# A change to a kernel

A Trainium2 kernel in raw Bass. Each change is traced through the code before it is run; then its result is given, and at the end why.

## The inputs

From the reference program:

~~~python
D_MODEL = 1024
BATCH = 1
SEQ = 128
DEPTH = 2
DEC_BATCH = 1
DEC_SEQ = 512
PAST_LEN = 128
GRID_W = 64
N_BRANCH = 4
BR_W = 256
MLA_H = 4
MLA_NOPE = 64
MLA_ROPE = 32
MLA_V = 64
MLA_Q_LORA = 256
MLA_KV_LORA = 128
GDN_H = 4
GDN_DK = 64
GDN_DV = 64
GDN_CHUNK = 64
SHORT_K = 3
HY_W = 256
HY_BANDS = 16
HY_EMB = 1 + 2 * HY_BANDS
HY_FH = 64
HY_SLOW_DECAY = math.log(1e-2) / 1.5
HY_FAST_DECAY = math.log(1e-2) / 0.3
DA_H = 4
DA_DK = 32
DA_DV = 64
D_FF = 4 * D_MODEL
ROPE_BASE = 10000.0
Q_BLOCK = 128
EPS = 1e-6
IN_SPLITS = (MLA_Q_LORA, MLA_KV_LORA, MLA_ROPE,
             GDN_H * GDN_DK, GDN_H * GDN_DK, GDN_H * GDN_DV, GDN_H * GDN_DV, 2 * GDN_H, 2 * GDN_H,
             3 * HY_W,
             DA_H * 2 * DA_DK, DA_H * 2 * DA_DK, DA_H * DA_DV,
             N_BRANCH * D_MODEL)
kernel_name = 'hybrid_diffusion_prefix_trunk'
~~~

The reference program's inputs, by name, type and shape:

~~~text
x_prompt: float32 [1, 128, 1024]
x_sample: float32 [1, 512, 1024]
cache_mla_ckv: float32 [1, 2, 128, 128]
cache_mla_kpe: float32 [1, 2, 128, 32]
cache_diff_k: float32 [1, 2, 128, 4, 2, 32]
cache_diff_v: float32 [1, 2, 128, 4, 64]
state_gdn: float32 [1, 2, 2, 4, 64, 64]
c: float32 [1, 1024]
c_ctx: float32 [1024]
w_ada: float32 [2, 1024, 6144]
b_ada: float32 [2, 6144]
norm_mix_w: float32 [2, 1024]
norm_mlp_w: float32 [2, 1024]
w_in: float32 [2, 1024, 7088]
mla_q_norm_w: float32 [2, 256]
mla_w_uq: float32 [2, 256, 384]
mla_kv_norm_w: float32 [2, 128]
mla_w_ukv: float32 [2, 128, 512]
gdn_conv_w: float32 [2, 3, 768]
gdn_a_log: float32 [2, 2, 4]
gdn_dt_bias: float32 [2, 2, 4]
gdn_norm_w: float32 [2, 64]
hy_conv_w: float32 [2, 3, 768]
hy_conv_b: float32 [2, 768]
hy_f_w1: float32 [2, 33, 64]
hy_f_b1: float32 [2, 64]
hy_f_w2: float32 [2, 64, 64]
hy_f_b2: float32 [2, 64]
hy_f_w3: float32 [2, 64, 512]
hy_f_freq: float32 [2, 64]
hy_d: float32 [2, 256]
da_lq1: float32 [2, 32]
da_lk1: float32 [2, 32]
da_lq2: float32 [2, 32]
da_lk2: float32 [2, 32]
da_norm_w: float32 [2, 64]
w_branch: float32 [2, 4, 256, 1024]
w_out: float32 [2, 1024, 1024]
mlp_w1: float32 [2, 1024, 4096]
mlp_w2: float32 [2, 4096, 1024]
final_norm_w: float32 [1024]
~~~

## The kernel

This version passes the check below. Parts that the changes do not touch are left out, as marked.

~~~python
import math
from contextlib import ExitStack
import numpy as np
import concourse.bass as bass
from concourse import mybir
F32 = mybir.dt.float32
F32R = mybir.dt.float32r
ALU = mybir.AluOpType
ACT = mybir.ActivationFunctionType
AX = mybir.AxisListType
P = 128
D = 1024
KC = D // P
DEPTH = 2
LAT, CTX = 512, 128
T = LAT + CTX
NT = T // P
SEGS = ((0, LAT), (LAT, T))
HALF = T // 2
# ... lines 20 to 24 left out
RING = 4
N_EARLY, N_LATE = 16, 32
N_ADA = N_EARLY + N_LATE
N_WIN, N_GATE, N_OUT = 24, 32, 8
GROUPS = 4
N_GROUP = 2 * KC + N_EARLY // GROUPS
# ... lines 31 to 36 left out
B_MLP = B_OUT + N_OUT
N_BLOCKS = B_MLP + GROUPS * N_GROUP
PER_SLOT = N_BLOCKS // RING
def mlp_at(q):
    return B_MLP + q + (q + 2) // 4
# ... lines 42 to 44 left out
W_GATE, W_OUT, W_MLP = N_WIN, N_WIN + N_GATE, N_WIN + N_GATE + N_OUT
CV = LAT + CTX + 2
PAD = CV + 2
# ... lines 48 to 67 left out
QUART = LAT // 2
DFT, DFT_W = layout([("ce", 2 * 2 * QUART), ("co", 2 * 2 * QUART), ("ci", 2 * 2 * QUART), ("csp", 2 * CTX), ("win", NT * 512), ("z", T)])
# ... lines 70 to 76 stand in the diff
        self.sem, self.per_layer, self.base, self.unit = sem, per_layer, base, unit
    def nth(self, l, n):
        return self.sem, (l * self.per_layer + (self.base + n)) * self.unit
class Chain:
    def __init__(self, eng, sem, per_layer):
        self.eng, self.sem, self.per_layer, self.n, self.l = eng, sem, per_layer, 0, 0
    def link(self, ins):
        ins.then_inc(self.sem, 1)
        self.n += 1
        self.eng.wait_ge(self.sem, self.l * self.per_layer + self.n)
def trunk(nc, ins, outs, links):
    ctx = ExitStack()
    with ctx:
        def sb(name, shape):
            return ctx.enter_context(nc.sbuf_tensor(name, shape, F32))
        def signal(name, per_layer, base=0, unit=1):
            return Signal(ctx.enter_context(nc.semaphore(name)), per_layer, base, unit)
        def sbr(name, shape):
            return ctx.enter_context(nc.sbuf_tensor(name, shape, F32R))
        h_high = sbr("h_high", [P, KC, T])
        stage = sb("stage", [P, 2, PAD])
        mod = sb("mod", [P, 48, 2])
        mod_a = sb("mod_a", [P, 2, KC, 2])
        rows_kept = sb("rows_kept", [P, 2, P])
        ab_raw = rows_kept.rearrange("p c n -> p (c n)")[:, 0:NT * 16]
        gt_half = sb("gt_half", [P, KC, 2])
        cond = sb("cond_s", [P, KC, 2])
# ... lines 104 to 109 stand in the diff
        w_proj = sbr("w_proj_high", [P, 2, P])
        x_kept = nc.dram_tensor("x_kept", [P, KC, T], F32, kind="Internal").ap()
        ARENA = 22016
        with ExitStack() as mixer:
            h = mixer.enter_context(nc.sbuf_tensor("h_norm", [P, KC, T], F32))
            arena = mixer.enter_context(nc.sbuf_tensor("arena", [P, ARENA], F32))
            ring = mixer.enter_context(nc.sbuf_tensor("w_ring", [P, RING, 10, P], F32))
            par = mixer.enter_context(nc.sbuf_tensor("par", [P, PAR_W], F32))
            con = mixer.enter_context(nc.sbuf_tensor("con", [P, CON_W], F32))
            bout = mixer.enter_context(nc.sbuf_tensor("bout", [P, 4, 2, T], F32))
        FLOW = ARENA - 3 * KC * T - 4 * KC * P
        h_low = sbr("h_low", [P, KC, T])
        z_high = sbr("z_high", [P, KC, T])
        z_low = sbr("z_low", [P, KC, T])
        flow = sb("flow", [P, FLOW])
        w_high = sbr("w_high", [P, 2, KC, P])
        w_low = sbr("w_low", [P, 2, KC, P])
        x = sb("x_res", [P, KC, T])
        W_END = ARENA - KC * T
        ring_low = sbr("w_ring_low", [P, RING, 10, P])
# ... lines 130 to 135 stand in the diff
            a, w = PAR[name]
            return par[rows, a:a + w]
        def c_(name, rows=slice(0, P)):
            a, w = CON[name]
            return con[rows, a:a + w]
# ... lines 141 to 157 left out
        dft = cv(DFT_W)
# ... lines 159 to 172 left out
        def table(name):
            a, w = DFT[name]
            return dft[:, a:a + w]
        ce, co, ci = (table(n).rearrange("p (k c f) -> p k c f", k=2, c=2) for n in ("ce", "co", "ci"))
# ... lines 177 to 182 stand in the diff
        hspec = dft[:, at_win:at_win + 2048].rearrange("p (f s c n) -> p f s c n", f=2, s=2, c=2)
# ... lines 184 to 251 left out
        hid_sq = tg
# ... lines 253 to 257 left out
        ring_in = [signal(f"ring_in{j}", PER_SLOT, N_EARLY // RING, 16) for j in range(RING)]
# ... lines 259 to 264 stand in the diff
        mod_ready = signal("mod_ready", 2)
        residual = signal("residual_added", 40, 1)
        x_squared = signal("x_squared", 16)
# ... lines 268 to 276 stand in the diff
        filt_arg = signal("filt_arg", 2)
# ... lines 278 to 380 left out
        gate_act = signal("gate_act", N_GATE)
# ... lines 382 to 393 stand in the diff
        hid_ready = signal("hid_ready", 32)
# ... lines 395 to 398 left out
# ... lines 399 to 404 stand in the diff
            return psA[:, 0:2, :] if f == 0 else psD[:, 1].rearrange("p (b n) -> p b n", b=2)
# ... lines 406 to 434 left out
        def late_at(b, i):
            return psD[:, b, 960 + 2 * i:962 + 2 * i]
        def dense_banks(b):
# ... lines 438 to 443 stand in the diff
        block = ctx.enter_context(nc.Block())
        @block.sync
        def _(sp):
            sp.dma_start(cond[:], ins["cond"]).then_inc(cond_in.sem, 16)
            sp.dma_start(con[:, 0:CON_FIRST], ins["const"][:, 0:CON_FIRST]).then_inc(const_in.sem, 16)
# ... lines 449 to 479 left out
        def _(pool):
# ... lines 481 to 487 left out
            def low_part(l, n, slot, more=0):
                pool.wait_ge(w_high_in.sem, l * N_SPLIT + more + (n + 1))
                g.tensor_tensor(w_low[:, n % 2], ring[:, slot, 0:KC, :], w_high[:, n % 2].bitcast(F32),
                                ALU.subtract).then_inc(w_low_in.sem, 1)
            def projection_low(l, i):
                pool.wait_ge(*proj_high_in.nth(l, i + 1))
                at = 2 * i % RING
# ... lines 495 to 506 stand in the diff
# ... lines 507 to 646 left out
        def _(pe):
            mm = nc.tensor.matmul
            def split_part(out, par_, k, w_, x_, first=False, final=False):
                for s in range(2):
                    last = mm(out[:, s, 0:HALF], w_[:, par_, k, :], x_[:, k, s * HALF:(s + 1) * HALF], start=first,
                              stop=final)
                return last
# ... lines 654 to 670 left out
            def landed(l, place, turns=0):
                j = place % RING
                pe.wait_ge(ring_in[j].sem, (l * PER_SLOT + turns + ((N_EARLY + place) // RING + 1)) * 16)
# ... lines 674 to 682 left out
            def first_norm_sum():
                for c in range(KC):
                    pe.wait_ge(*x_squared.nth(0, c + 1))
                    for a, b in SEGS:
# ... lines 687 to 730 stand in the diff
                pe.nop().then_inc(block_done.sem, 1)
            def gate_input_rows(l):
                for part, src in enumerate((h_high, h_low)):
# ... lines 734 to 744 left out
            def hyena(l):
                flat = psA[0:64, 2:4, :].rearrange("p b n -> p (b n)")
                def windowed(tiles):
                    for t in tiles:
                        if t in (2, 3):
# ... lines 750 to 756 stand in the diff
                for a, b in SEGS:
# ... lines 758 to 1353 left out
            def mlp_group(l, g, start=False):
                def early(j):
                    landed(l, early_at(j), g * (N_GROUP // RING))
                    rows_of(psA[:, 1, 0:P], early_at(j) % RING, j, PACK).then_inc(block_done.sem, 1)
                def turn_early(j):
                    if j == PACK - 1:
                        turn_rows(l, psA[:, 0, bass.ds(g * (2 * PACK), 2 * PACK)], N_LATE, PACK, g)
# ... lines 1361 to 1369 stand in the diff
                    else:
                        pe.wait_ge(hid_relu.sem, l * 32 + g * 8 + (j - 1))
                    dense_split(dense_banks(j % 2), j % 2, h_high, h_low, (w_low_in.sem, weights_at(j)))
                    if j % 4 == 1:
                        early(j // 4)
                    if j % 4 == 2:
                        turn_early(j // 4)
                for m in range(KC):
                    pe.wait_ge(w_high_in.sem, weights_at(KC + m))
                    if m < 2:
                        pe.wait_ge(hid_relu.sem, l * 32 + g * 8 + (7 + m))
                    else:
                        pe.wait_ge(residual.sem, l * 40 + g * 8 + (1 + 8 + m - 1))
                    dense_split(dense_banks(m % 2), m % 2, z_high, z_low, (w_low_in.sem, weights_at(KC + m)),
                                (lambda k: (hid_ready.sem, l * 32 + g * 8 + (k + 1))) if m == 0 else None)
                    if m % 4 == 1:
                        early(2 + m // 4)
                    if m % 4 == 2:
                        turn_early(2 + m // 4)
# ... lines 1389 to 1403 left out
            for l in range(DEPTH):
# ... lines 1405 to 1410 left out
                mla(l)
# ... lines 1412 to 1422 stand in the diff
            chain = Chain(act, act_chain.sem, links[1])
            def evac(l, n, dst):
                act.wait_ge(*block_done.nth(l, n + 1))
                a(halves(dst), dense_banks(n % 2)[:, :, 0:HALF], ACT.Copy).then_inc(dense_out.sem, 1)
            def evac_apart(l, n, lat, ctx_):
                act.wait_ge(*block_done.nth(l, n + 1))
                src = dense_banks(n % 2)
                a(lat[:, 0:HALF], src[:, 0, 0:HALF], ACT.Copy)
                a(lat[:, HALF:LAT], src[:, 1, 0:LAT - HALF], ACT.Copy)
                a(ctx_, src[:, 1, LAT - HALF:HALF], ACT.Copy).then_inc(dense_out.sem, 1)
            def win_high(l, n):
                high_part(l, n, n)
# ... lines 1435 to 1442 stand in the diff
                act.wait_ge(ring_in[j].sem, (l * PER_SLOT + turns + ((N_EARLY + place) // RING + 1)) * 16)
                act.wait_ge(block_done.sem, l * N_BLOCKS + turns * RING + (RING + N_EARLY + place - back + 1))
                a(w_high[:, n % 2], ring[:, j, 0:KC, :], ACT.Copy).then_inc(w_high_in.sem, 1)
# ... lines 1446 to 1481 stand in the diff
# ... lines 1482 to 1512 left out
                def square(c):
                    act.wait_ge(*g_silu.nth(l, c + 1))
                    a(rn[:, c], qkv[:, c], ACT.Square).then_inc(qk_sq.sem, 1)
# ... lines 1516 to 1745 left out
            def mlp_high(l, q, g):
                high_part(l, mlp_at(q), W_MLP + q, g * (N_GROUP // RING), 2 if q < 2 else mlp_at(q) - mlp_at(q - 2))
            def mlp_group(l, g, made, at_end=False):
                for q in range(made, 1):
                    mlp_high(l, q, g)
# ... lines 1751 to 1772 stand in the diff
            act.wait_ge(cond_in.sem, 16)
            a(cond_t[:], cond[:], ACT.Tanh, scale=0.5).then_inc(cond_tanh.sem, 1)
# ... lines 1775 to 1786 stand in the diff
# ... lines 1787 to 1789 left out
# ... lines 1790 to 1803 stand in the diff
            v = nc.vector
            chain = Chain(dve, dve_chain.sem, links[0])
            link = chain.link
            def norm_scale(which, name):
                return v.scalar_tensor_tensor(out=mod_a[:, which], in0=mod[:, which * 24 + 8:which * 24 + 16],
# ... lines 1809 to 1836 stand in the diff
                i = n % 6
                if bias is None:
                    link(v.tensor_scalar(dst, st[:, 1:1 + CV], w[:, 3 * i + 1:3 * i + 2], None, ALU.mult))
# ... lines 1840 to 1857 left out
            def hyena(l):
                w, bias = p_("hcw"), p_("hcb")
                r = slice(0, 64)
                flat = psA[0:64, 2:4, :].rearrange("p b n -> p (b n)")[:, 0:T]
                def windowed(tiles):
                    for t in tiles:
# ... lines 1864 to 1866 left out
# ... lines 1867 to 1873 stand in the diff
                        sin_arg(l, 2, flat, p_("hb2", r), r)
# ... lines 1875 to 1880 stand in the diff
# ... lines 1881 to 2309 left out
            def mla(l):
# ... lines 2311 to 2331 left out
                for n in range(4):
                    dve.wait_ge(*d_rot_ps.nth(l, n + 1))
                    dst = (d_q if n < 2 else d_k)[:, n % 2, 0:LAT]
# ... lines 2335 to 2337 left out
                for n in range(5):
                    dve.wait_ge(*rot_ps.nth(l, n + 1))
                    dst = m_q[64:96, n - 1, 0:LAT] if n else kpe[64:96, 0:LAT]
# ... lines 2341 to 2353 left out
            def merge(l):
                for i in range(N_FLOW, N_GATE):
# ... lines 2356 to 2360 left out
                    v.scalar_tensor_tensor(out=halves(mt), in0=halves(tg[:, b]), scalar=1.0, in1=ps, op0=ALU.add, op1=ALU.mult)\
                        .then_inc(proj_used.sem, 1)
                    dve.wait_ge(*proj_used.nth(l, i + 1))
# ... lines 2364 to 2371 stand in the diff
                TAIL = (N_GATE - N_FLOW) // 2
# ... lines 2373 to 2380 left out
                norm_scale(1, "nmlp").then_inc(mod_ready.sem, 1)
                dve.wait_ge(*mod_ready.nth(l, 2))
            def sum_squares(l, c, at_end):
                n = at_end * (KC - 2) + c
# ... lines 2385 to 2391 stand in the diff
                        sum_squares(l, m - 1, 0)
# ... lines 2393 to 2398 stand in the diff
                mlp_group(l, GROUPS - 1, True)
            def mlp_group(l, g, at_end):
                def keep_early(j):
                    dve.wait_ge(block_done.sem,
                                l * N_BLOCKS + g * N_GROUP + (RING + N_EARLY + early_at(j) + 1))
                    keep_rows(psA[:, 1, 0:P], N_LATE)
                for j in range(KC):
                    dve.wait_ge(hid_square.sem, l * 32 + g * 8 + (j + 1))
                    v.tensor_copy(z_high[:, j], hid_sq[:, j % 2]).then_inc(hid_high.sem, 1)
                    dve.wait_ge(hid_high.sem, l * 32 + g * 8 + (j + 1))
                    v.tensor_tensor(z_low[:, j], hid_sq[:, j % 2], z_high[:, j].bitcast(F32), ALU.subtract)\
                        .then_inc(hid_ready.sem, 1)
# ... lines 2411 to 2421 stand in the diff
            v.scalar_tensor_tensor(out=cond_t[:], in0=cond_t[:], scalar=1.0, in1=cond[:], op0=ALU.add, op1=ALU.mult)\
                .then_inc(first_rows_in.sem, 1)
            dve.wait_ge(first_rows_in.sem, 1)
            v.tensor_scalar(cond_pad[:, :, 2 * PACK - 2:2 * PACK], cond_t[:], 0.5, None, ALU.mult).then_inc(residual.sem, 1)
            for i in range(N_EARLY // RING):
                dve.wait_ge(block_done.sem, RING + (i + 1) * RING)
                v.tensor_copy(first_rows[:, i * P:(i + 1) * P], psA[:, i, 0:P]).then_inc(first_rows_in.sem, 1)
# ... lines 2429 to 2439 stand in the diff
                dve.wait_ge(*turned_ps.nth(l, 0))
                link(v.tensor_tensor(mod[:, 0:16], psA[:, 0, 0:32].rearrange("p (m s) -> p m s", s=2),
# ... lines 2442 to 2448 stand in the diff
                mla(l)
# ... lines 2450 to 2459 stand in the diff
        "w_mlp": (DEPTH, GROUPS * 2 * KC, P, KC * P), "par": (DEPTH, P, PAR_W), "dft": (P, DFT_W)}
# ... lines 2461 to 2464 left out
    def put(dst, table, name, value, rows=slice(0, P)):
# ... lines 2466 to 2497 left out
    dft = np.zeros((P, DFT_W), np.float32)
    f = np.arange(QUART)
    halves = {}
    for name, n in (("ce", np.arange(0, LAT, 2)), ("co", np.arange(1, LAT, 2))):
        a = 2 * np.pi * ((n[:, None] * f[None]) % (2 * LAT)) / (2 * LAT)
        halves[name] = np.stack([np.cos(a), np.sin(a)], 1)
# ... lines 2504 to 2529 left out
    con, dft = constants()
# ... lines 2531 to 2596 left out
def build(nc):
    ins = {k: nc.dram_tensor(f"in_{k}", s, F32, kind="ExternalInput").ap() for k, s in SPEC.items()}
    outs = {k: nc.dram_tensor(f"out_{k}", s, F32, kind="ExternalOutput").ap() for k, s in OUTS.items()}
# ... lines 2600 to 2609 left out
    st = r["out_state"].reshape(DEPTH, 2, 64, 2, 2, 64).transpose(0, 3, 4, 1, 2, 5)
# ... lines 2611 to 2614 left out
~~~

## The check

Each version is built for the chip and then run in the instruction-level simulator with its race detector on. The run must end, and the outputs must be finite and agree with the reference within bounds. A version can fail by a data race, a semaphore race, a deadlock, NaN or inf, wrong values, a read of memory that it has not written, or a refusal by the build. The simulator fills memory that was never written with NaN and refuses most reads of bytes that still belong to an earlier tile. The race detector takes semaphore waits and drains, with what follows from them, as order. Queue order serves between TensorE's matmuls and transposes, except in the row-tile case below; on another engine it does not order a compute instruction's write after an earlier compute instruction's read, whatever the distance. It also counts as data races, when nothing orders them, two engines on one PSUM bank and 32-partition quadrant, reads included; two matmuls from different row tiles of one tiling mode into one bank and quadrant; and two Pool instructions in which different Q7 cores both read or both write the same 16 partitions, the cores being counted from each operand's start partition. A wait on an engine's compute instruction covers its earlier compute instructions. Most reads of SBUF or PSUM bytes last written under another tensor's name are refused, padding included.

## Change 1, to the kernel above

~~~diff
--- before.py
+++ after.py
@@ -70,7 +70,7 @@
 TWO_PI_HI = 6.28125
 TWO_PI_LO = 2 * math.pi - TWO_PI_HI
 ROUND = 12582912.0
-DVE_LINKS = 227
+DVE_LINKS = 235
 ACT_LINKS = 7
 class Signal:
     def __init__(self, sem, per_layer, base=0, unit=1):
@@ -104,6 +104,7 @@
         cond_pad = sb("cond_pad", [P, KC, 32 + 2 * (PACK - 1)])
         cond_t = sb("cond_t", [P, KC, 2])
         rs = sb("rs", [P, T])
+        shift_s = sb("shift_of_two_blocks", [P, 2, 2])
         lam_s = sb("lam_s", [P, 72])
         att_s = sb("att_s", [P, 240])
         q_pad_odd = sb("q_pad_odd", [P, 4, P])
@@ -130,6 +131,7 @@
         par_high = sbr("par_reused", [P, PAR_W])
         con_high = sbr("con_reused", [P, CON_W])
         bout_low = sbr("bout_low", [P, 4, 2, T])
+        sqs = bout.rearrange("p b c t -> p (b c) t")
         psD = ctx.enter_context(nc.psum_tensor("ps_dense", [P, 2, 1024], F32))
         psA = ctx.enter_context(nc.psum_tensor("ps_aux", [P, 4, 512], F32))
         def p_(name, rows=slice(0, P)):
@@ -177,6 +179,8 @@
         dcsp = table("csp").rearrange("p (c f) -> p c f", c=2)
         win = table("win").rearrange("p (t c) -> p t c", t=NT)
         zf = table("z")[0:33]
+        at_z = DFT["z"][0]
+        assert at_z + DFT["z"][1] == DFT_W
         at_win = DFT["win"][0]
         v_odd = flat_filt[:, 0:1024].rearrange("p (f c n) -> p f c n", f=2, c=2)
         vspec = flat_filt[:, 1024:2048].rearrange("p (s c n) -> p s c n", s=2, c=2)
@@ -259,6 +263,7 @@
         block_done = signal("block_done", N_BLOCKS, RING + N_EARLY)
         params_in = signal("params_and_tables_in", 2, 0, 16)
         dft_in = signal("dft_in", 1, 0, 16)
+        z_in = signal("filter_positions_in", 1, 0, 16)
         first_rows_in = signal("condition_and_first_rows_in", 0)
         rows_in = signal("modulation_rows_in", N_TURN)
         turned_ps = signal("modulation_turned_ps", N_TURN, N_EARLY // PACK)
@@ -268,9 +273,9 @@
         squares_in = signal("squares_summed", 2 * (KC - 2))
         sumsq_done = signal("sumsq_done", 2)
         rstd_ready = signal("rstd_ready", 2)
-        x_scaled = signal("x_scaled", 16)
-        h_ready = signal("h_ready", 16)
-        h_last = signal("context_columns_shifted", 16)
+        x_scaled = signal("x_and_unscaled_blocks_scaled", KC + 2)
+        h_shifted = signal("first_h_shifted", 0)
+        y_used = signal("unscaled_steps_done", 2 * KC)
         dense_out = signal("dense_out", N_WIN)
         conv_out = signal("conv_out", 12)
         filt_ps = signal("filt_ps", 2 + NT)
@@ -382,12 +387,11 @@
         proj_used = signal("proj_used", N_GATE)
         x_out = signal("x_kept_out", 1, 0, 16)
         x_back = signal("x_back", KC, 0, 16)
-        merged_high = signal("merged_high", KC)
         merged_ready = signal("merged_ready", KC)
         w_high_in = signal("w_high_ready", N_SPLIT)
         w_low_in = signal("w_low_ready", N_SPLIT)
-        h_high_in = signal("h_high_ready", 2 * KC)
-        h_split = signal("h_split", 2 * KC)
+        h_high_in = signal("unscaled_and_h_high_ready", 2 * KC)
+        h_low_in = signal("unscaled_and_h_low_ready", 2 * KC)
         hid_relu = signal("hid_relu", 32)
         hid_square = signal("hid_square", 32)
         hid_high = signal("hid_high", 32)
@@ -399,6 +403,20 @@
         dve_chain = signal("dve_chain", 0)
         act_chain = signal("act_chain", 0)
         held_waits = signal("held_waits", 0)
+        def norm_of(l, which):
+            return 2 * l + which
+        def y_high_of(l, which, c):
+            return h_high_in.nth(norm_of(l, which), c + 1)
+        def y_low_of(l, which, c):
+            return h_low_in.nth(norm_of(l, which), c + 1)
+        def h_high_of(l, which, c):
+            return h_high_in.nth(norm_of(l, which), KC + c + 1)
+        def h_low_of(l, which, c):
+            return h_low_in.nth(norm_of(l, which), KC + c + 1)
+        def y_step(l, which, n):
+            return y_used.nth(norm_of(l, which) - 1, n)
+        def block_scaled(l, which, b):
+            return x_scaled.nth(norm_of(l, which), KC + b + 1)
         def halves(ap):
             return ap.rearrange("p (s n) -> p s n", s=2)
         def spectrum(f):
@@ -438,6 +456,13 @@
             return psD[:, b, :].rearrange("p (s n) -> p s n", s=2)
         def aux_banks(b):
             return psA[:, 2 * b:2 * b + 2, :]
+        def sum_bank(l, which):
+            if l == 0 and which == 0:
+                return psD[:, 0, :]
+            b = 0 if which else 2
+            return psA[:, b:b + 2, :].rearrange("p b n -> p (b n)")
+        def shift_bank(which):
+            return psA[:, 3 if which else 1, 400:404]
         def held(eng, *event):
             eng.wait_ge(*event)
             eng.nop().then_inc(held_waits.sem, 1)
@@ -495,12 +520,17 @@
                 g.tensor_tensor(ring_low[:, at, KC:KC + 2, :], ring[:, at, KC:KC + 2, :], w_proj[:].bitcast(F32), ALU.subtract)\
                     .then_inc(proj_low_in.sem, 1)
             for l in range(DEPTH):
+                if l:
+                    for n in range(2):
+                        low_part(l, n, n)
                 held(pool, *residual.nth(l, 0))
                 held(pool, *block_done.nth(l, 0))
-                pool.dma_start(dft, ins["dft"]).then_inc(dft_in.sem, 16)
-                for n in range(2):
-                    low_part(l, n, n)
-                held(pool, *x_scaled.nth(l, KC))
+                pool.dma_start(zf, ins["dft"][0:33, at_z:DFT_W]).then_inc(z_in.sem, 16)
+                pool.dma_start(dft[:, 0:at_z], ins["dft"][:, 0:at_z]).then_inc(dft_in.sem, 16)
+                if l == 0:
+                    for n in range(2):
+                        low_part(l, n, n)
+                held(pool, *x_scaled.nth(norm_of(l, 0), KC))
                 pool.dma_start(x_kept, x[:]).then_inc(x_out.sem, 16)
                 for n in range(2, 8):
                     low_part(l, n, n % RING)
@@ -687,44 +717,100 @@
                         last = mm(psD[:, 0, a:b], c_("ones"), h[:, c, a:b], start=c == 0, stop=c == KC - 1)
                 last.then_inc(sumsq_done.sem, 1)
             def norm_sum(l, at_end):
+                out = sum_bank(l + at_end, 1 - at_end)
                 pe.wait_ge(*squares_in.nth(l, (1 + at_end) * (KC - 2)))
                 for a, b in SEGS:
-                    mm(psD[:, 0, a:b], c_("ones"), h[:, KC - 2, a:b], start=True, stop=False)
+                    mm(out[:, a:b], c_("ones"), sqs[:, KC - 2, a:b], start=True, stop=False)
                 pe.wait_ge(*x_squared.nth(l, (2 + at_end) * KC))
                 for a, b in SEGS:
-                    last = mm(psD[:, 0, a:b], c_("ones"), h[:, KC - 1, a:b], start=False, stop=True)
+                    last = mm(out[:, a:b], c_("ones"), sqs[:, KC - 1, a:b], start=False, stop=True)
                 last.then_inc(sumsq_done.sem, 1)
             def filter_first(l):
                 pe.wait_ge(const_rest_in.sem, 32)
                 pe.wait_ge(*params_in.nth(l, 1))
-                pe.wait_ge(*dft_in.nth(l, 1))
+                pe.wait_ge(*z_in.nth(l, 1))
                 out = psA[0:64, 2:4, :].rearrange("p b n -> p (b n)")
                 for a, b in SEGS:
                     last = mm(out[:, a:b], p_("w1", slice(0, 33)), zf[:, a:b], start=True, stop=True)
                 last.then_inc(filt_ps.sem, 1)
-            def first_blocks(l, which):
-                n = W_MLP if which else 0
+            def first_blocks():
                 for kk in range(0, KC, 2):
                     for b in range(2):
                         if kk == 0:
-                            if which:
-                                pe.wait_ge(*residual.nth(l, 7 + b))
-                            pe.wait_ge(*w_low_in.nth(l, n + b + 1))
+                            pe.wait_ge(*w_low_in.nth(0, b + 1))
                         for k in (kk, kk + 1):
                             if b == 0:
-                                pe.wait_ge(*h_high_in.nth(l, which * KC + k + 1))
+                                pe.wait_ge(*h_high_of(0, 0, k))
                             split_part(dense_banks(b), b, k, w_high, h_high, k == 0)
                             split_part(dense_banks(b), b, k, w_low, h_high)
                 for b in range(2):
                     for k in range(KC):
                         if b == 0:
-                            pe.wait_ge(*h_split.nth(l, which * KC + k + 1))
-                        if which == 0 and b == 0 and k == 0:
-                            filter_first(l)
+                            pe.wait_ge(*h_low_of(0, 0, k))
+                        if b == 0 and k == 0:
+                            filter_first(0)
                         last = split_part(dense_banks(b), b, k, w_high, h_low, False, k == KC - 1)
                     last.then_inc(block_done.sem, 1)
+            def unscaled_blocks(l, which):
+                n = W_MLP if which else 0
+                pe.wait_ge(*mod_ready.nth(l, 1 + which))
+                for b in range(2):
+                    place = mlp_at(b) if which else b
+                    landed(l, place)
+                    for k in range(KC):
+                        last = mm(shift_bank(which)[:, 2 * b:2 * b + 2], ring[:, place % RING, k, :],
+                                  mod[:, which * 24 + k, 0:2], start=k == 0, stop=k == KC - 1)
+                last.then_inc(y_used.sem, 1)
+                def rest_of_second(k):
+                    if k == 0:
+                        pe.wait_ge(*w_low_in.nth(l, n + 2))
+                    split_part(dense_banks(1), 1, k, w_low, h_high).then_inc(y_used.sem, 1)
+                for k in range(KC):
+                    if k == 2:
+                        norm_sum(l if which else l - 1, 1 - which)
+                    pe.wait_ge(*y_high_of(l, which, k))
+                    for b in range(2):
+                        if k == 0:
+                            pe.wait_ge(*w_high_in.nth(l, n + b + 1))
+                            if not which:
+                                pe.wait_ge(*residual.nth(l - 1, 39 + b))
+                        split_part(dense_banks(b), b, k, w_high, h_high, k == 0)
+                        if b == 0:
+                            if k == 0:
+                                pe.wait_ge(*w_low_in.nth(l, n + 1))
+                            split_part(dense_banks(b), b, k, w_low, h_high)
+                    if k:
+                        rest_of_second(k - 1)
+                rest_of_second(KC - 1)
+                for b in range(2):
+                    for k in range(KC):
+                        if b == 0:
+                            pe.wait_ge(*y_low_of(l, which, k))
+                        last = split_part(dense_banks(b), b, k, w_high, h_low, False, k == KC - 1)
+                        if b == 1 and k < KC - 1:
+                            last.then_inc(y_used.sem, 1)
+                    last.then_inc(block_done.sem, 1)
+                    if b == 0 and not which:
+                        pe.wait_ge(*rstd_ready.nth(l, 1))
+                        filter_first(l)
+            def next_block(l, which, low_ready):
+                out = dense_banks(0)
+                pe.wait_ge(*block_scaled(l, which, 0))
+                for k in range(KC):
+                    pe.wait_ge(*h_high_of(l, which, k))
+                    split_part(out, 0, k, w_high, h_high, k == 0)
+                pe.wait_ge(*low_ready)
+                for k in range(KC):
+                    split_part(out, 0, k, w_low, h_high)
+                for k in range(KC):
+                    pe.wait_ge(*h_low_of(l, which, k))
+                    last = split_part(out, 0, k, w_high, h_low, False, k == KC - 1)
+                last.then_inc(block_done.sem, 1)
             def win_block(l, n):
                 pe.wait_ge(*w_high_in.nth(l, n + 1))
+                if n == 2 and l:
+                    next_block(l, 0, w_low_in.nth(l, n + 1))
+                    return
                 pe.wait_ge(*dense_out.nth(l, n - 1))
                 dense_split(dense_banks(n % 2), n % 2, h_high, h_low, w_low_in.nth(l, n + 1))
             for _ in range(RING):
@@ -750,7 +836,10 @@
                             pe.wait_ge(*filt_out.nth(l, t - 1))
                         mm(psA[:, t % 2 if t < 4 else 2, :], ssin[0:64, t * P:(t + 1) * P], p_("w3", slice(0, 64)), start=True,
                            stop=True).then_inc(filt_ps.sem, 1)
-                first_blocks(l, 0)
+                if l:
+                    unscaled_blocks(l, 0)
+                else:
+                    first_blocks()
                 held(pe, *mod_ready.nth(l, 1))
                 win_block(l, 2)
                 held(pe, *filt_sin.nth(l, 1))
@@ -1361,9 +1450,12 @@
                 def weights_at(j):
                     return l * N_SPLIT + g * (2 * KC) + (W_MLP + j + 1)
                 if start:
-                    first_blocks(l, 1)
+                    unscaled_blocks(l, 1)
                     early(0)
-                for j in range(2 if start else 0, KC):
+                    pe.wait_ge(w_high_in.sem, weights_at(2))
+                    next_block(l, 1, (w_low_in.sem, weights_at(2)))
+                    turn_early(0)
+                for j in range(3 if start else 0, KC):
                     pe.wait_ge(w_high_in.sem, weights_at(j))
                     if j < 2:
                         pe.wait_ge(residual.sem, l * 40 + g * 8 + (1 + 7 + j))
@@ -1412,11 +1504,9 @@
                 attention(l)
                 merge(l)
                 out_proj(l)
-                pe.wait_ge(*mod_ready.nth(l, 2))
-                norm_sum(l, 0)
                 mlp(l)
-                pe.wait_ge(*residual.nth(l, 39))
-                norm_sum(l, 1)
+            pe.wait_ge(*residual.nth(DEPTH - 1, 39))
+            norm_sum(DEPTH - 1, 1)
         @block.scalar
         def _(act):
             a = nc.scalar.activation
@@ -1435,8 +1525,14 @@
             def evac_conv(l, n):
                 if n >= 2:
                     act.wait_ge(*conv_out.nth(l, n - 1))
-                evac_apart(l, n, stage[:, n % 2, 1:1 + LAT], stage[:, n % 2, 3 + LAT:3 + T])
-                if n + 2 < 14:
+                lat, ctx_ = stage[:, n % 2, 1:1 + LAT], stage[:, n % 2, 3 + LAT:3 + T]
+                if l and n < 2:
+                    act.wait_ge(*block_scaled(l, 0, n))
+                    a(lat, lat, ACT.Identity, bias=shift_s[:, n, 0:1])
+                    a(ctx_, ctx_, ACT.Identity, bias=shift_s[:, n, 1:2]).then_inc(dense_out.sem, 1)
+                else:
+                    evac_apart(l, n, lat, ctx_)
+                if n + 2 < 14 and not (l and n == 0):
                     win_high(l, n + 2)
             def high_part(l, place, n, turns=0, back=2):
                 j = place % RING
@@ -1446,36 +1542,48 @@
             def projection_high(l, i):
                 act.wait_ge(*block_done.nth(l, B_GATE + 2 * i))
                 a(w_proj[:], ring[:, 2 * i % RING, KC:KC + 2, :], ACT.Copy).then_inc(proj_high_in.sem, 1)
-            def square(l, c, n):
+            def square(l, c, n, dst=sqs):
                 act.wait_ge(*residual.nth(l, n))
-                a(h[:, c], x[:, c], ACT.Square).then_inc(x_squared.sem, 1)
+                a(dst[:, c], x[:, c], ACT.Square).then_inc(x_squared.sem, 1)
             def squares(l):
+                act.wait_ge(*mod_ready.nth(l, 2))
                 for c in range(KC):
                     if c + 2 < N_OUT:
                         high_part(l, B_OUT + c + 2, W_OUT + c + 2)
+                    if c == KC - 2:
+                        mlp_high(l, 0, 0)
                     if c == KC - 1:
-                        mlp_high(l, 0, 0)
                         nc.scalar.preload_act_table(ACT.Ln)
+                        mlp_high(l, 1, 0)
                     square(l, c, c + 1)
+                    unscaled_high(1, c)
+            def unscaled_high(which, c):
+                for s, (p, q) in enumerate(SEGS):
+                    last = a(h_high[:, c, p:q], x[:, c, p:q], ACT.Identity, scale=mod_a[:, which, c, s:s + 1])
+                last.then_inc(h_high_in.sem, 1)
             def root(l, which):
                 act.wait_ge(*sumsq_done.nth(l, which + 1))
-                chain.link(a(rs[:], psD[:, 0, 0:T], ACT.Ln, scale=1.0 / D, bias=c_("eps")))
+                chain.link(a(rs[:], sum_bank(l, which)[:, 0:T], ACT.Ln, scale=1.0 / D, bias=c_("eps")))
                 a(rs[:], rs[:], ACT.Exp, scale=-0.5).then_inc(rstd_ready.sem, 1)
-                if which:
-                    mlp_high(l, 1, 0)
-            def modulate(l, which):
-                act.wait_ge(*mod_ready.nth(l, 1 + which))
+            def modulate():
                 for c in range(KC):
-                    act.wait_ge(*x_scaled.nth(l, which * KC + c + 1))
-                    a(h[:, c, 0:LAT], h[:, c, 0:LAT], ACT.Identity, scale=mod_a[:, which, c, 0:1],
-                      bias=mod[:, which * 24 + c, 0:1]).then_inc(h_ready.sem, 1)
-                    high_of_h(l, which * KC + c, c)
-                    if which == 0 and c == 0:
-                        win_high(l, 1)
-            def high_of_h(l, n, c):
-                act.wait_ge(*h_ready.nth(l, n + 1))
-                act.wait_ge(*h_last.nth(l, n + 1))
-                a(h_high[:, c], h[:, c], ACT.Copy).then_inc(h_high_in.sem, 1)
+                    act.wait_ge(*h_shifted.nth(0, c + 1))
+                    a(h_high[:, c], h[:, c], ACT.Copy).then_inc(h_high_in.sem, 1 if c else KC + 1)
+                    if c == 0:
+                        win_high(0, 1)
+            def shifted(l, which):
+                for c in range(KC):
+                    act.wait_ge(*x_scaled.nth(norm_of(l, which), c + 1))
+                    act.wait_ge(*y_step(l, which, 1 + c + 1))
+                    for s, (p, q) in enumerate(SEGS):
+                        last = a(h_high[:, c, p:q], sqs[:, c, p:q], ACT.Identity,
+                                 bias=mod[:, which * 24 + c, s:s + 1])
+                    last.then_inc(h_high_in.sem, 1)
+                    if c == 5:
+                        if which:
+                            mlp_high(l, 2, 0)
+                        else:
+                            win_high(l, 2)
             def hyena(l):
                 def sine(n):
                     act.wait_ge(*filt_arg.nth(l, n))
@@ -1751,22 +1859,39 @@
                 for j in range(KC):
                     if j + 1 >= made:
                         mlp_high(l, j + 1, g)
-                    act.wait_ge(block_done.sem, l * N_BLOCKS + g * N_GROUP + (RING + N_EARLY + mlp_at(j) + 1))
-                    if j >= 2:
-                        act.wait_ge(hid_ready.sem, l * 32 + g * 8 + (j - 1))
-                    a(halves(hid_sq[:, j % 2]), dense_banks(j % 2)[:, :, 0:HALF], ACT.Relu).then_inc(hid_relu.sem, 1)
+                    if made and j < 2:
+                        act.wait_ge(*block_scaled(l, 1, j))
+                        for s, (p, q) in enumerate(SEGS):
+                            last = a(hid_sq[:, j, p:q], hid_sq[:, j, p:q], ACT.Relu, bias=shift_s[:, j, s:s + 1])
+                        last.then_inc(hid_relu.sem, 1)
+                    else:
+                        act.wait_ge(block_done.sem, l * N_BLOCKS + g * N_GROUP + (RING + N_EARLY + mlp_at(j) + 1))
+                        if j >= 2:
+                            act.wait_ge(hid_ready.sem, l * 32 + g * 8 + (j - 1))
+                        a(halves(hid_sq[:, j % 2]), dense_banks(j % 2)[:, :, 0:HALF], ACT.Relu).then_inc(hid_relu.sem, 1)
                     act.wait_ge(hid_relu.sem, l * 32 + g * 8 + (j + 1))
                     a(hid_sq[:, j % 2], hid_sq[:, j % 2], ACT.Square).then_inc(hid_square.sem, 1)
                 for m in range(1, KC):
                     mlp_high(l, KC + m, g)
                     if at_end and m >= 2:
                         square(l, m - 2, 8 + g * 8 + m - 1)
-                if at_end:
+                if at_end and l + 1 < DEPTH:
+                    win_high(l + 1, 0)
+                    square(l, KC - 2, 8 + g * 8 + KC - 1)
+                    nc.scalar.preload_act_table(ACT.Ln)
+                    act.wait_ge(*mod_ready.nth(l + 1, 1))
+                    for c in range(5):
+                        unscaled_high(0, c)
+                    win_high(l + 1, 1)
+                    square(l, KC - 1, 8 + g * 8 + KC)
+                    for c in range(5, KC):
+                        unscaled_high(0, c)
+                elif at_end:
                     nc.scalar.preload_act_table(ACT.Ln)
                     for m in (KC - 2, KC - 1):
                         square(l, m, 8 + g * 8 + m + 1)
             def mlp(l):
-                mlp_group(l, 0, 2)
+                mlp_group(l, 0, 3)
                 with act.Fori(0, GROUPS - 2) as g:
                     mlp_group(l, g + 1, 0)
                 mlp_group(l, GROUPS - 1, 0, True)
@@ -1775,12 +1900,15 @@
             act.wait_ge(x_in.sem, 16)
             act.wait_ge(const_in.sem, 16)
             for c in range(KC):
-                square(0, c, 0)
+                square(0, c, 0, h)
             for l in range(DEPTH):
                 chain.l, chain.n = l, 0
                 root(l, 0)
-                win_high(l, 0)
-                modulate(l, 0)
+                if l:
+                    shifted(l, 0)
+                else:
+                    win_high(l, 0)
+                    modulate()
                 act.wait_ge(const_rest_in.sem, 32)
                 hyena(l)
                 gdn(l)
@@ -1790,14 +1918,14 @@
                 high_part(l, B_OUT + 1, W_OUT + 1, 0, 3)
                 squares(l)
                 root(l, 1)
-                modulate(l, 1)
+                shifted(l, 1)
                 mlp(l)
                 n_links = chain.n
             assert n_links == links[1], ("ACT_LINKS", n_links)
             chain.l, chain.n = DEPTH, 0
             root(DEPTH, 0)
             for c in range(KC):
-                act.wait_ge(*x_scaled.nth(DEPTH, c + 1))
+                act.wait_ge(*x_scaled.nth(norm_of(DEPTH, 0), c + 1))
                 a(h[:, c], h[:, c], ACT.Identity, scale=c_("fin")[:, c:c + 1]).then_inc(y_ready.sem, 1)
         @block.vector
         def _(dve):
@@ -1809,28 +1937,70 @@
                                               scalar=1.0, in1=p_(name).unsqueeze(2).to_broadcast([P, KC, 2]),
                                               op0=ALU.add, op1=ALU.mult)
             def norm(l, which):
-                ahead = l == 0 and which == 0
-                if not ahead:
+                if l == DEPTH:
                     dve.wait_ge(*rstd_ready.nth(l, which + 1))
                 if l == DEPTH:
                     scale_all()
                     return
-                for c in range(KC + 1):
-                    if c < KC and not ahead:
-                        v.tensor_tensor(h[:, c], x[:, c], rs[:], ALU.mult).then_inc(x_scaled.sem, 1)
-                    if c:
-                        dve.wait_ge(*x_scaled.nth(l, which * KC + c))
-                        v.tensor_scalar(h[:, c - 1, LAT:T], h[:, c - 1, LAT:T], mod_a[:, which, c - 1, 1:2],
-                                        mod[:, which * 24 + c - 1, 1:2], ALU.mult, ALU.add).then_inc(h_last.sem, 1)
+                def first_shift(c):
+                    dve.wait_ge(*x_scaled.nth(0, c + 1))
+                    for s, (p, q) in enumerate(SEGS):
+                        last = v.tensor_scalar(h[:, c, p:q], h[:, c, p:q], mod_a[:, 0, c, s:s + 1], mod[:, c, s:s + 1],
+                                               ALU.mult, ALU.add)
+                    last.then_inc(h_shifted.sem, 1)
+                first_shift(0)
                 for c in range(KC):
-                    low_of_h(l, which * KC + c, c)
-            def scale_all():
+                    if c + 1 < KC:
+                        first_shift(c + 1)
+                    dve.wait_ge(*h_high_of(0, 0, c))
+                    v.tensor_tensor(h_low[:, c], h[:, c], h_high[:, c].bitcast(F32), ALU.subtract)                        .then_inc(h_low_in.sem, 1 if c else KC + 1)
+            def unscaled_low(l, which, c):
+                dve.wait_ge(*y_high_of(l, which, c))
+                for s, (p, q) in enumerate(SEGS):
+                    last = v.scalar_tensor_tensor(out=h_low[:, c, p:q], in0=x[:, c, p:q], scalar=mod_a[:, which, c, s:s + 1],
+                                                  in1=h_high[:, c, p:q].bitcast(F32), op0=ALU.mult, op1=ALU.subtract)
+                last.then_inc(h_low_in.sem, 1)
+            def keep_shift(l, which):
+                dve.wait_ge(*y_step(l, which, 1))
+                v.tensor_copy(shift_s.rearrange("p b s -> p (b s)"), shift_bank(which))
+            def scaled_norm(l, which):
+                def shifted_low(c):
+                    dve.wait_ge(*h_high_of(l, which, c))
+                    if c < KC - 1:
+                        dve.wait_ge(*y_step(l, which, 1 + KC + c + 1))
+                    else:
+                        dve.wait_ge(*block_done.nth(l, (mlp_at(1) if which else 1) + 1))
+                    for s, (p, q) in enumerate(SEGS):
+                        last = v.scalar_tensor_tensor(out=h_low[:, c, p:q], in0=sqs[:, c, p:q],
+                                                      scalar=mod[:, which * 24 + c, s:s + 1],
+                                                      in1=h_high[:, c, p:q].bitcast(F32), op0=ALU.add, op1=ALU.subtract)
+                    last.then_inc(h_low_in.sem, 1)
+                def scale_block(b):
+                    dve.wait_ge(*block_done.nth(l, (mlp_at(b) if which else b) + 1))
+                    src = dense_banks(b)
+                    if which:
+                        last = v.tensor_tensor(halves(hid_sq[:, b]), src[:, :, 0:HALF], halves(rs[:]), ALU.mult)
+                    else:
+                        st = stage[:, b]
+                        v.tensor_tensor(st[:, 1:1 + HALF], src[:, 0, 0:HALF], rs[:, 0:HALF], ALU.mult)
+                        v.tensor_tensor(st[:, 1 + HALF:1 + LAT], src[:, 1, 0:LAT - HALF], rs[:, HALF:LAT], ALU.mult)
+                        last = v.tensor_tensor(st[:, 3 + LAT:3 + T], src[:, 1, LAT - HALF:HALF], rs[:, LAT:T], ALU.mult)
+                    last.then_inc(x_scaled.sem, 1)
+                dve.wait_ge(*rstd_ready.nth(l, which + 1))
                 for c in range(KC):
-                    v.tensor_tensor(h[:, c], x[:, c], rs[:], ALU.mult).then_inc(x_scaled.sem, 1)
-            def low_of_h(l, n, c):
-                dve.wait_ge(*h_high_in.nth(l, n + 1))
-                v.tensor_tensor(h_low[:, c], h[:, c], h_high[:, c].bitcast(F32), ALU.subtract)\
-                    .then_inc(h_split.sem, 1)
+                    for s, (p, q) in enumerate(SEGS):
+                        last = v.scalar_tensor_tensor(out=sqs[:, c, p:q], in0=x[:, c, p:q], scalar=mod_a[:, which, c, s:s + 1],
+                                                      in1=rs[:, p:q], op0=ALU.mult, op1=ALU.mult)
+                    last.then_inc(x_scaled.sem, 1)
+                scale_block(0)
+                shifted_low(0)
+                shifted_low(1)
+                scale_block(1)
+                for c in range(2, KC):
+                    shifted_low(c)
+            def scale_all(more=0):
+                for c in range(KC):
+                    v.tensor_tensor(h[:, c], x[:, c], rs[:], ALU.mult).then_inc(x_scaled.sem, 1 if c + 1 < KC else 1 + more)
             def conv(l, n, dst, w, bias):
                 dve.wait_ge(*dense_out.nth(l, n + 1))
                 st = stage[:, n % 2]
@@ -1867,7 +2037,6 @@
                         f, b = hprod[:, at:at + 256], hprod[:, at + 256:at + 512]
                         v.tensor_tensor(filt[:, t, 0], f, b, ALU.add)
                         v.tensor_tensor(filt[:, t, 1], b, f, ALU.subtract).then_inc(filt_out.sem, 1)
-                dve.wait_ge(*dft_in.nth(l, 1))
                 sin_arg(l, 1, flat, p_("hb1", r), r)
                 for n, dst in enumerate((hx0[:, 0], hx0[:, 1], hx1[:, 0], hx1[:, 1], hv[:, 0], hv[:, 1])):
                     if n == 2:
@@ -1875,6 +2044,7 @@
                     conv(l, n, dst, w, bias)
                     if n == 3:
                         dve.wait_ge(*x_out.nth(l, 1))
+                        dve.wait_ge(*dft_in.nth(l, 1))
                     if n in (3, 4):
                         windowed(((0, 1), (2, 3, 4))[n - 3])
                 dve.wait_ge(*ab_rows_ps.nth(l, 1))
@@ -2364,8 +2534,7 @@
                     link(v.tensor_tensor(x[:, d], x[:, d], mt, ALU.add))
                     if i < N_GATE - KC:
                         continue
-                    v.tensor_copy(z_high[:, d], x[:, d]).then_inc(merged_high.sem, 1)
-                    dve.wait_ge(*merged_high.nth(l, d + 1))
+                    link(v.tensor_copy(z_high[:, d], x[:, d]))
                     v.tensor_tensor(z_low[:, d], x[:, d], z_high[:, d].bitcast(F32), ALU.subtract)\
                         .then_inc(merged_ready.sem, 1)
                 dve.wait_ge(*turned_ps.nth(l, N_LATE))
@@ -2385,7 +2554,7 @@
                 dve.wait_ge(*x_squared.nth(l, (1 + at_end) * KC + c + 1))
                 if c > 1:
                     dve.wait_ge(*squares_in.nth(l, n - 1))
-                v.tensor_tensor(h[:, c], h[:, c], h[:, c - 1], ALU.add).then_inc(squares_in.sem, 1)
+                v.tensor_tensor(sqs[:, c], sqs[:, c], sqs[:, c - 1], ALU.add).then_inc(squares_in.sem, 1)
             def out_proj(l):
                 for m in range(KC):
                     if m >= 2:
@@ -2393,6 +2562,10 @@
                     dve.wait_ge(*block_done.nth(l, B_OUT + m + 1))
                     dve.wait_ge(*x_back.nth(l, m + 1))
                     add_residual(x[:, m], aux_banks(m % 2), gt_half[:, m]).then_inc(residual.sem, 1)
+                    if m:
+                        unscaled_low(l, 1, m - 1)
+                unscaled_low(l, 1, KC - 1)
+                keep_shift(l, 1)
             def mlp(l):
                 with dve.Fori(0, GROUPS - 1) as g:
                     mlp_group(l, g, False)
@@ -2411,11 +2584,20 @@
                 for m in range(KC):
                     if at_end and m >= 2:
                         sum_squares(l, m - 1, 1)
+                    if at_end and m == KC - 1 and l + 1 < DEPTH:
+                        for c in range(2):
+                            unscaled_low(l + 1, 0, c)
                     dve.wait_ge(block_done.sem, l * N_BLOCKS + g * N_GROUP + (RING + N_EARLY + mlp_at(KC + m) + 1))
                     dve.wait_ge(residual.sem, l * 40 + g * 8 + (1 + m + 1))
                     add_residual(x[:, m], dense_banks(m % 2), mod[:, 40 + m]).then_inc(residual.sem, 1)
                     if m == 5:
                         keep_early(PACK - 1)
+                    if at_end and m == KC - 2 and l + 1 < DEPTH:
+                        begin(l + 1)
+                if at_end and l + 1 < DEPTH:
+                    for c in range(2, KC):
+                        unscaled_low(l + 1, 0, c)
+                    keep_shift(l + 1, 0)
             v.memset(cond_pad[:], 0.0)
             v.memset(stage[:], 0.0)
             dve.wait_ge(cond_tanh.sem, 1)
@@ -2429,11 +2611,11 @@
                 if i == 2:
                     dve.wait_ge(x_in.sem, 16)
                     dve.wait_ge(*rstd_ready.nth(0, 1))
-                    scale_all()
+                    scale_all(2)
             dve.wait_ge(x_in.sem, 16)
-            for l in range(DEPTH):
+            def begin(l):
+                assert l == 0 or chain.n == links[0], ("DVE_LINKS", chain.n)
                 chain.l, chain.n = l, 0
-                dve.wait_ge(*residual.nth(l, 0))
                 dve.wait_ge(*params_in.nth(l, 1))
                 v.memset(stage[:, :, 0:1], 0.0)
                 link(v.memset(stage[:, :, 1 + LAT:3 + LAT], 0.0))
@@ -2442,7 +2624,13 @@
                                      p_("bada")[:, 0:16].unsqueeze(2).to_broadcast([P, 16, 2]), ALU.add))
                 norm_scale(0, "nmix").then_inc(mod_ready.sem, 1)
                 dve.wait_ge(*mod_ready.nth(l, 1))
-                norm(l, 0)
+            for l in range(DEPTH):
+                if l == 0:
+                    dve.wait_ge(*residual.nth(0, 0))
+                    begin(0)
+                    norm(0, 0)
+                else:
+                    scaled_norm(l, 0)
                 dve.wait_ge(const_rest_in.sem, 32)
                 hyena(l)
                 gdn(l)
@@ -2450,10 +2638,9 @@
                 attention(l)
                 merge(l)
                 out_proj(l)
-                norm(l, 1)
+                scaled_norm(l, 1)
                 mlp(l)
-                n_links = chain.n
-            assert n_links == links[0], ("DVE_LINKS", n_links)
+            assert chain.n == links[0], ("DVE_LINKS", chain.n)
             norm(DEPTH, 0)
 SPEC = {"const": (P, CON_W), "x": (P, KC, T), "cond": (P, KC, 2), "w_early": (DEPTH, N_EARLY, P, KC * P), "w_late": (DEPTH, N_LATE, P, KC * P),
         "w_in": (DEPTH, N_WIN, P, KC * P), "w_gate": (DEPTH, N_GATE, P, 10 * P), "w_out": (DEPTH, N_OUT, P, KC * P),
~~~

### Trace

1. Hunks in order.
- DVE_LINKS goes 227 to 235.
- `shift_s` is added (16 bytes per partition). `sqs` is a view of `bout`, 8 rows of T. `at_z` is added.
- Semaphores: `z_in`, `h_shifted`, `y_used` (16 per norm) and `h_low_in` are added. `x_scaled` becomes 10 per norm.
- Helpers: `norm_of`, `y_step`, `block_scaled`, `sum_bank` (psD 0, psA 0:2 or psA 2:4) and `shift_bank` (psA bank 3 or bank 1, columns 400:404).
- Pool: the dft DMA is split in two, and the low parts of layer 1 move ahead of it.
- PE: `norm_sum` reads `sqs`. `first_blocks` serves layer 0 only. `unscaled_blocks` and `next_block` are new, and so is the order in `mlp_group(start)`.
- ACT: unscaled high parts, `shifted`, in-place bias on `stage` and `hid_sq`, earlier weight splits.
- - DVE: `unscaled_low`, `keep_shift`, `scaled_norm`, `begin(l+1)` inside the last MLP group, and a link for each `z_high` copy in `merge`.

2. Link count. In `merge` the copy of `z_high` runs for i = 24..31, eight times, and each is now `link(...)`. 227 + 8 = 235. `begin` resets `chain.n` to 0 in the last group, after the assertion, and the printed lines after it in `mlp` contain no link. The assertion closes.

3. Semaphore totals.
- `x_scaled`: the first norm gives 7 + (1 + 2) = 10. Each later norm gives 8 + 2 = 10. The final one waits on nth(4, c+1) = 40 + c + 1. Agrees.
- `h_high_in`: the first norm gives (8 + 1) + 7 = 16, and `h_high_of(0,0,0)` waits for 9. Later norms give 8 unscaled + 8 final. `h_low_in` follows the same pattern.
- `y_used`: 1 for the shift, 8 from `rest_of_second`, 7 from the last loop of block 1, so 16. `y_step(0,1,n)` is nth(0,n). Agrees.

4. Names of bytes. `h_low` lies over `h_norm` and `bout_low` over `bout`. Squares are written through `bout` and read through `bout`. In layer 0 `square(0,c,0,h)` and `first_norm_sum` both use `h`. The scaled row goes to `sqs`, is read by ACT and DVE as `sqs`, and the result goes to `h_high`/`h_low`, which PE reads. No foreign name is read.

5. Does `begin(l+1)` at m = 6 of the last group lock up? It waits `turned_ps.nth(l+1,0)`. PE turns those rows after m = 6 (`m % 4 == 2`, j = 3), and `keep_early(PACK-1)` ran at m = 5. PE's m = 7 waits `residual` for l*40 + 24 + 15, which is the add of m = 5. No cycle here. It also waits `params_in.nth(l+1,1)`; the DMA for that is in lines left out, so nothing can be concluded from it.

6. ACT at that place. `win_high(l+1,0)` waits for all blocks but the last. `square(6)` waits residual nth(l,39), signalled at m = 6 before `begin`. `mod_ready.nth(l+1,1)` follows from `begin`. The unscaled highs 0..4 need no later event. DVE at m = 7 wants square 6 and highs 0 and 1, all ahead of ACT's wait for the last block. Closed.

7. ACT in `squares`. At c = 6, `mlp_high(l,0,0)` needs block B_OUT+6. That block's weights were split at c = 4, and its banks need residual m = 4. At c = 7, `mlp_high(l,1,0)` needs B_OUT+7, whose weights were split at c = 5. No cycle.

8. psA bank 3 with which = 1. DVE `out_proj` reads `aux_banks(m % 2)`. For m = 7 that is psA[:, 2:4], banks 2 and 3:
`add_residual(x[:, m], aux_banks(m % 2), gt_half[:, m]).then_inc(residual.sem, 1)`.
PE, once block B_OUT+7 is issued, runs `unscaled_blocks(l, 1)`. It waits `mod_ready.nth(l, 2)`, incremented at the end of `merge`, before any residual of `out_proj`. Then `landed` waits on weight DMAs for places B_MLP and B_MLP+1. Then it issues `mm(shift_bank(which)[:, 2 * b:2 * b + 2], ...)`, which writes psA[:, 3, 400:404] on all four quadrants.
Does either wait imply that the m = 7 add is complete? `mod_ready` is older. The ring slots were last used by blocks before B_OUT+7, so their reload does not need the m = 7 add by its purpose. The removed PE lines were `mod_ready` and `norm_sum(l, 0)`. The latter waited on `x_squared` for all eight rows, and `square(l, 7, 8)` waits for the eighth residual. That wait now sits at k == 2, after the shift matmuls. The removed `residual.nth(l, 7 + b)` was a second guard. Nothing printed orders the DVE read of bank 3 before the TensorE write. Disjoint columns do not help: the Trainium skill's PSUM page says that a TensorE write and a VectorE read on one bank and quadrant collide whatever the columns.

9. psA banks 0 and 1 with which = 1. `norm_sum(l, 0)` writes `sum_bank(l, 1)` = psA[:, 0:2]. Its write follows residual m = 6 through squares 6, so the m = 6 read is covered. ACT `root(l, 1)` then reads both banks: `a(rs[:], sum_bank(l, which)[:, 0:T], ACT.Ln, ...)`. PE goes on through the unscaled products, which wait on `y_high_of`, `y_low_of` and `w_low_in`, and then runs `early(0)`, `rows_of(psA[:, 1, 0:P], ...)`. Is there a wait on `rstd_ready`? `pe.wait_ge(*rstd_ready.nth(l, 1))` is under `if b == 0 and not which`, so it is skipped. The `y_low` of row 7 comes from DVE, which has not yet waited for `rstd_ready`; that wait opens `scaled_norm`. `next_block` waits `block_scaled`, but only after `early(0)`. So the ACT read of bank 1 and the PE write into bank 1 are also unordered in the printed lines. The matmuls between give time, not a semaphore. The body of `rows_of` is left out.

10. The same places with which = 0. The shift goes to bank 1 after `mod_ready.nth(l,1)`, which DVE signals after `keep_early(3)` read bank 1. The sums go to banks 2 and 3, and `filter_first` waits `rstd_ready` before writing there. Those two close.

11. `dft_in` moved to n == 3. `filter_first` needs only `zf`, covered by `z_in`. `windowed`, which follows n = 3, is the first printed DVE use of the rest. Closed.

12. Weighing. The counts agree, no cycle shows, and names are consistent. Two PSUM bank conflicts remain in layer 0 at the second norm. The first met is the shift matmul into bank 3 against the DVE read of the last output block, with only `mod_ready` and weight DMAs in front of it. The second is `early(0)` into bank 1 against the Ln that reads the sums. The tail of PE's `out_proj` is in omitted lines and could hold a guard for the first, though not naturally for the second. The forecast is a data race.

Verdict before the run: it fails with a data race (chance of passing: 18 in 100).

### Result

The version failed with a data race.

~~~text
PsumBankConflict: PSUM bank conflict (core 0): DVE READ(ps_aux) and the earlier PE WRITE(ps_aux) both use PSUM bank 7, partitions 0-31, and nothing orders them: the earlier instruction is PE instruction #6329 and engine DVE is only synchronized with PE instructions through #6318.
Prior Instruction I-9389 :  PE Matmult out=[dt.float32@ps_aux_set+1938:[[2048, 128], [1, 2]]] in=[dt.float32@mod_set+52:[[96, 128], [1, 2]], dt.float32@w_ring_set+1536:[[5120, 128], [1, 128]]] start_tensor_calc=False stop_tensor_calc=False tile_size=(128, 128) tile_position=(0, 0) 
Current Instruction I-27881 : DVE TensorScalarPtr out=[dt.float32@x_res_set+4800:[[5120, 128], [1, 192]]] in=[dt.float32@ps_aux_set+1536:[[2048, 128], [1, 192]], dt.float32@gt_half_set+14:[[16, 128], [1, 1]], dt.float32@x_res_set+4800:[[5120, 128], [1, 192]]] op0=AluOpType.mult reverse0=False op1=AluOpType.add reverse1=False apply_transpose=False is_tensor_scalar_addr=False is_scalar_tensor_tensor=True is_tensor_tensor_scan=False negate_second_output=False 
~~~

## Trying a fix

Step 8 found it: offset 1938 is bank 3, column 402, of `psA` (bank 7), written by the shift matmul; DVE's read is block 7's add. `residual.nth(l, KC)` must precede it. Step 9's `early(0)` likewise needs `rstd_ready.nth(l, 2)`.

~~~diff
--- before.py
+++ after.py
@@ -755,4 +755,6 @@
                 n = W_MLP if which else 0
                 pe.wait_ge(*mod_ready.nth(l, 1 + which))
+                if which:
+                    pe.wait_ge(*residual.nth(l, KC))
                 for b in range(2):
                     place = mlp_at(b) if which else b
@@ -1452,4 +1454,5 @@
                 if start:
                     unscaled_blocks(l, 1)
+                    pe.wait_ge(*rstd_ready.nth(l, 2))
                     early(0)
                     pe.wait_ge(w_high_in.sem, weights_at(2))
~~~

The eighth residual comes from the very add that reads bank 3, and it needs no shift product. `rstd_ready` follows the `Ln`, whose sums PE issued at k == 2, so neither wait closes a cycle. No semaphore count or space changes. The main risk is a fault that the first one hid, such as `begin(l + 1)` waiting on a parameter DMA whose own waits are in left-out lines. Passing is more likely than not. Chance of passing: 72 in 100.

The patched version passed the check.

The run confirms that with both waits the check finds nothing more in this kernel; the patched version was not run on a chip. The patch cures the fault. It gives up the overlap with the m = 7 add of the shift matmuls and of the PE work between them and the `x_squared` wait in `norm_sum(l, 0)`; the PE work after that wait already followed the add. The `rstd_ready` wait was not tested alone, and the need for it rests in part on left-out lines, the body of `rows_of` among them. The forecast's `begin(l + 1)` worry rested on left-out lines and did not come true.

## Why change 1 failed

The rule, from the message and the Trainium skill's PSUM page, is that two engines must not use one bank and quadrant unordered, even in disjoint columns. That page measures a TensorE write against a VectorE read as `PSUM_COLLISION` with wrong data, so a chip is harmed when they overlap. Before the change `norm_sum(l, 0)` stood first, and its wait for all eight squares, each behind its residual, held PE back until the m = 7 add was over.

The trace in hindsight. Step 8 decided it, and its deciding facts hold, as do the totals of steps 2 and 3. The left-out tail of PE's `out_proj` is settled by the message as holding no guard. Step 9's second fault, `early(0)` writing bank 1 while Ln reads the sums, is not in the message, and no run tested it alone. The patched version orders it with `rstd_ready.nth(l, 2)`. Step 5 left the `params_in` wait open; the patched version keeps that `begin` placement and passes, so it does not deadlock in the simulator. Step 10 did not examine the `keep_shift` read of bank 1; the same placement passes.

To carry over. When a change puts a new matmul output into a bank that another engine still drains, or moves a wait later past new matmuls, list the last access by another engine to each bank and quadrant and find a wait that covers it, on that access or on something that follows from it; here the wait that covered the m = 7 add came only after the shift matmuls.
